# A change to a kernel

A Trainium2 kernel in Tile for eight cores. Each change is traced through the code before it is run; then its result is given, and at the end why.

## The inputs

From the reference program:

~~~python
D_MODEL = 1024
BATCH = 1
SEQ = 1024
DEPTH = 1
HEAD_DIM = 64
H_GROUP = D_MODEL // 128
W_GROUP = H_GROUP * HEAD_DIM
N_GROUPS = 3
D_MIX = N_GROUPS * W_GROUP
D_IN = N_GROUPS * 4 * W_GROUP + H_GROUP
CHUNK = 64
N_LEFT_CHUNKS = 8
BAND = (N_LEFT_CHUNKS + 1) * CHUNK
REL_CLIP = 128
Q_BLOCK = 128
EPS = 1e-6
kernel_name = "hymba_style_sb_chunk_fox_hybrid"
_drawn_inputs = setup_float32
def setup_float32(seed: int = 0) -> dict:
    key = jax.random.key(0)
    ks = jax.random.split(key, 10)
    f32 = jnp.float32
    x = jax.random.normal(ks[0], (BATCH, SEQ, D_MODEL), f32)
    norm_g = 1.0 + 0.02 * jax.random.normal(ks[1], (DEPTH, D_MODEL), f32)
    w_in = jax.random.normal(ks[2], (DEPTH, D_MODEL, D_IN), f32) * D_MODEL ** -0.5
    b_forget = 3.0 + 0.5 * jax.random.normal(ks[3], (DEPTH, H_GROUP), f32)
    q_norm_ch = 1.0 + 0.02 * jax.random.normal(ks[4], (DEPTH, HEAD_DIM), f32)
    k_norm_ch = 1.0 + 0.02 * jax.random.normal(ks[5], (DEPTH, HEAD_DIM), f32)
    q_norm_fox = 1.0 + 0.02 * jax.random.normal(ks[6], (DEPTH, HEAD_DIM), f32)
    k_norm_fox = 1.0 + 0.02 * jax.random.normal(ks[7], (DEPTH, HEAD_DIM), f32)
    rel_bias = 0.5 * jax.random.normal(ks[8], (DEPTH, H_GROUP, 2 * REL_CLIP + 1), f32)
    w_out = jax.random.normal(ks[9], (DEPTH, D_MIX, D_MODEL), f32) * D_MIX ** -0.5
    return {"x": x, "norm_g": norm_g, "w_in": w_in, "b_forget": b_forget,
            "q_norm_ch": q_norm_ch, "k_norm_ch": k_norm_ch,
            "q_norm_fox": q_norm_fox, "k_norm_fox": k_norm_fox,
            "rel_bias": rel_bias, "w_out": w_out}
def setup_float32(seed=0):
    import zlib
    import numpy as np
    out = dict(_drawn_inputs(seed))
    spreads = {}
    factors = {'norm_g': 6.671,
     'q_norm_ch': 8.0,
     'k_norm_ch': 8.0,
     'q_norm_fox': 8.0,
     'k_norm_fox': 8.0,
     'rel_bias': 3.834}
    for name, (base, spread) in spreads.items():
        noise = np.random.default_rng([zlib.crc32(name.encode()), seed]).standard_normal(out[name].shape)
        drawn = base * np.exp(spread * noise) if base else spread * noise
        out[name] = __import__('jax').numpy.asarray(drawn.astype(out[name].dtype))
    for name, factor in factors.items():
        out[name] = (out[name] * factor).astype(out[name].dtype)
    return out
def setup_inputs():
    return {k: jnp.asarray(v).astype(jnp.bfloat16) for k, v in setup_float32(0).items()}
~~~

## The kernel

This version passes the check below.

~~~python
import concourse.bass as bass
import concourse.tile as tile
from concourse import mybir
from concourse import replica_groups as rgs
BF = mybir.dt.bfloat16
FH = mybir.dt.float16
F32 = mybir.dt.float32
ALU = mybir.AluOpType
ACT = mybir.ActivationFunctionType
AX = mybir.AxisListType
NEG = -1.0e30
def input_shard_spec():
    return {}
def kernel(tc, ins, outs):
    nc = tc.nc
    x, w_in, w_out = ins["x"], ins["w_in"], ins["w_out"]
    out = outs[0]
    pid = nc.partition_id()
    S, D, NB = 1024, 1024, 8
    import contextlib
    with contextlib.ExitStack() as ctx:
        ctx.enter_context(nc.allow_non_contiguous_dma(reason="small strided parameter loads"))
        const = ctx.enter_context(tc.tile_pool(name="const", bufs=1))
        work = ctx.enter_context(tc.tile_pool(name="work", bufs=2))
        ps = ctx.enter_context(tc.tile_pool(name="ps", bufs=6, space=bass.MemoryType.PSUM))
        dram = ctx.enter_context(tc.tile_pool(name="dram", bufs=1, space=bass.MemoryType.DRAM))
        ET = mybir.EngineType
        MAN = {ET.Activation, ET.DVE, ET.PE, ET.Pool}
        ctx.enter_context(tc.manual_schedule(engines=MAN))
        def pst():
            return ps.tile([128, 512], F32, name="ps")
        def ptt(dt):
            return ps.tile([128, 1024], dt, name="pt", tag="pt", bufs=2)
        xall = const.tile([128, NB, D], BF, name="xall")
        xn = [xall[:, b, :] for b in range(NB)]
        wq = const.tile([128, 8, 129], BF, name="wq")
        wn = const.tile([128, 8, 256], BF, name="wn")
        wv = const.tile([128, 8, 384], BF, name="wv")
        def load_x(b, eng):
            eng.dma_start(out=xn[b], in_=x[0, b * 128:(b + 1) * 128, :])
        def load_w(dst, sec, n):
            col = pid * n + sec * 512
            nc.sync.dma_start(out=dst, in_=w_in[0, :, bass.ds(col, n)].rearrange("(k p) c -> p k c", p=128))
        gcol_b = const.tile([128, 8], BF, name="gcol_b")
        rb = const.tile([1, 257], BF, name="rb")
        load_x(0, nc.scalar)
        nc.scalar.dma_start(out=gcol_b[:], in_=ins["norm_g"][0, :].rearrange("(k p) -> p k", p=128))
        load_x(1, nc.scalar)
        load_x(2, nc.scalar)
        load_w(wq[:, :, 0:64], 0, 64)
        load_w(wq[:, :, 64:128], 1, 64)
        load_w(wq[:, :, 128:129], 12, 1)
        bfg_b = const.tile([128, 1], BF, name="bfg_b")
        nc.sync.dma_start(out=bfg_b[:], in_=ins["b_forget"][0:1, bass.ds(pid, 1)].to_broadcast([128, 1]))
        for b in range(3, 8):
            load_x(b, nc.sync)
        nc.sync.dma_start(out=rb[:], in_=ins["rel_bias"][0, bass.ds(pid, 1), :])
        for j, sec in enumerate((4, 5, 8, 9)):
            load_w(wn[:, :, 64 * j:64 * j + 64], sec, 64)
        gn_b = const.tile([128, 3], BF, name="gn_b")
        colv = lambda a: ins[a][0, :].rearrange("(p o) -> p o", o=1)
        nc.sync.dma_start(out=gn_b[0:64, 0:1], in_=colv("q_norm_ch"))
        nc.sync.dma_start(out=gn_b[64:128, 0:1], in_=colv("k_norm_ch"))
        nc.sync.dma_start(out=gn_b[0:64, 1:2], in_=colv("q_norm_fox"))
        nc.sync.dma_start(out=gn_b[0:64, 2:3], in_=colv("k_norm_fox"))
        for g in range(3):
            load_w(wv[:, :, 64 * g:64 * g + 64], 4 * g + 2, 64)
        for g in range(3):
            load_w(wv[:, :, 192 + 64 * g:192 + 64 * g + 64], 4 * g + 3, 64)
        def tri(name, dt, val_on, val_off, op, base, cm, step):
            t = const.tile([128, 128], dt, name=name)
            nc.gpsimd.memset(t[:], val_on)
            nc.gpsimd.affine_select(out=t[:], in_=t[:], pattern=[[step, 128]], compare_op=op,
                                    fill=val_off, base=base, channel_multiplier=cm)
            return t
        idb = tri("idb", BF, 1.0, 0.0, ALU.is_equal, 0, 1, -1)
        mhalf = const.tile([128, 4], F32, name="mhalf")
        nc.gpsimd.memset(mhalf[:], -0.5)
        warm = const.tile([128, 512], BF, name="warm")
        nc.vector.memset(warm[:], 0.0)
        idh = const.tile([128, 128], FH, name="idh")
        nc.vector.tensor_copy(idh[:], idb[:])
        gcol = const.tile([128, 8], F32, name="gcol")
        for _ in range(7):
            p = pst()
            nc.tensor.matmul(p[:], warm[:, 0:128], warm[:], start=True, stop=True)
        hT = const.tile([128, 8, S], BF, name="hT")
        ss = const.tile([128, 8], F32, name="ss")
        rr = const.tile([128, 8], F32, name="rr")
        rh = const.tile([128, 8], F32, name="rh")
        e64 = const.tile([128, 8], F32, name="e64")
        ms = const.tile([128, 8], F32, name="ms")
        def stats(b):
            sq = work.tile([128, D], BF, name="sqx")
            c = slice(b, b + 1)
            nc.scalar.activation(sq[:], xn[b], ACT.Square, accum_out=ss[:, c])
        def stats1(b):
            c = slice(b, b + 1)
            nc.gpsimd.tensor_scalar(ms[:, c], ss[:, c], 1.0 / D, 1e-6, op0=ALU.mult, op1=ALU.add)
            nc.gpsimd.tensor_tensor(rr[:, c], ms[:, c], mhalf[:, 0:1], op=ALU.pow)
        def stats2():
            nc.gpsimd.tensor_scalar(e64[:], ms[:], 64e-6, None, op0=ALU.mult)
            nc.gpsimd.tensor_scalar(rh[:], rr[:], 0.5, None, op0=ALU.mult)
        def xT(b):
            p = ptt(BF)
            for k in range(8):
                nc.tensor.transpose(p[:, k * 128:(k + 1) * 128], xn[b][:, k * 128:(k + 1) * 128], idb[:])
            nc.vector.tensor_copy(hT[:, :, b * 128:(b + 1) * 128], p[:].rearrange("p (k t) -> p k t", k=8))
        wqs = const.tile([128, 8, 129], FH, name="wqs")
        wns = const.tile([128, 8, 256], FH, name="wns")
        wvs = const.tile([128, 8, 384], FH, name="wvs")
        def scale_w(dst, src, ks=range(8), eng=None):
            for k in ks:
                if eng is None:
                    nc.vector.tensor_scalar(dst[:, k, :], src[:, k, :], gcol[:, k:k + 1], None, op0=ALU.mult)
                else:
                    eng.activation(dst[:, k, :], src[:, k, :], ACT.Copy, scale=gcol[:, k:k + 1])
        qk = {n: const.tile([66, S], FH, name=n) for n in ("qS", "kS", "qC", "kC", "qF", "kF")}
        qS, kS, qC, kC, qF, kF = (qk[n] for n in ("qS", "kS", "qC", "kC", "qF", "kF"))
        nS = [const.tile([128, 128], FH, name=f"nS{b}") for b in range(2)]
        fb = const.tile([128, 8], F32, name="fb")
        fl = const.tile([128, 8], F32, name="fl")
        bfg = const.tile([128, 1], F32, name="bfg")
        vv = const.tile([128, 8, 3, 64], BF, name="vv")
        sg = const.tile([128, 8, 192], F32, name="sg")
        pS = {}
        def proj_sb(b):
            p = pst()
            for k in range(8):
                nc.tensor.matmul(p[:, 0:129], hT[:, k, b * 128:(b + 1) * 128], wqs[:, k, :],
                                 start=(k == 0), stop=(k == 7))
            n = work.tile([128, 128], FH, name="nS", bufs=4)
            nc.vector.tensor_scalar(n[:], p[:, 0:128], rr[:, b:b + 1], None, op0=ALU.mult)
            nc.scalar.activation(fb[:, b:b + 1], p[:, 128:129], ACT.Identity, scale=rr[:, b:b + 1], bias=bfg[:])
            pS[b] = n
        def sb_T(b):
            pt = pst()
            pv_ = pt[:].bitcast(FH) if hasattr(pt[:], "bitcast") else pt[:]
            for j in range(2):
                nc.tensor.transpose(pv_[:, j * 128:(j + 1) * 128], pS[b + j][:], idh[:])
            cs = slice(b * 128, (b + 2) * 128)
            nc.vector.tensor_scalar(qS[0:64, cs], pv_[0:64, 0:256], 0.125, None, op0=ALU.mult)
            nc.scalar.activation(kS[0:64, cs], pv_[64:128, 0:256], ACT.Copy)
        pre = const.tile([128, 8], F32, name="fpre")
        zero8 = const.tile([128, 8], F32, name="zero8")
        def fox_scan():
            nc.scalar.activation(fl[:], fb[:], ACT.Softplus, scale=-1.0)
            nc.vector.memset(pre[:, 0:1], 0.0)
            nc.vector.tensor_tensor_scan(pre[:, 1:8], fl[:, 0:7], zero8[:, 0:7], 0.0, op0=ALU.add, op1=ALU.add)
        def fox_cum():
            p = pst()
            nc.tensor.matmul(p[:, 0:8], ucum[:], fl[:], start=True, stop=False)
            nc.tensor.matmul(p[:, 0:8], onesf[:], pre[:], start=False, stop=True)
            nc.vector.tensor_copy(nn[:, :, 258], p[:, 0:8])
            nc.vector.tensor_tensor(nn[:, :, 259], p[:, 0:8], nn[:, :, 258], op=ALU.subtract)
        st = {}
        nn = const.tile([128, 8, 260], FH, name="nn")
        def proj_norm(b):
            p = pst()
            for k in range(8):
                nc.tensor.matmul(p[:, 0:256], hT[:, k, b * 128:(b + 1) * 128], wns[:, k, :],
                                 start=(k == 0), stop=(k == 7))
            sq = work.tile([128, 256], F32, name="sqh")
            nc.scalar.activation(sq[:], p[:, 0:256], ACT.Square)
            st["q", b] = (p, sq)
        def norm_red(b):
            p, sq = st["q", b]
            r = work.tile([128, 8], F32, name="rsh", bufs=4)
            nc.vector.tensor_reduce(r[:, 0:4], sq[:].rearrange("p (g c) -> p g c", g=4), axis=AX.X, op=ALU.add)
            nc.gpsimd.tensor_scalar(r[:, 4:8], r[:, 0:4], e64[:, b:b + 1], None, op0=ALU.add)
            nc.gpsimd.tensor_tensor(r[:, 4:8], r[:, 4:8], mhalf[:], op=ALU.pow)
            st["n", b] = (p, r)
        def norm_mul(b):
            p, r = st["n", b]
            n = nn[:, b, :]
            bc = lambda c: r[:, c:c + 2].unsqueeze(2).to_broadcast([128, 2, 64])
            nc.vector.tensor_tensor(n[:, 0:128].rearrange("p (g c) -> p g c", g=2),
                                    p[:, 0:128].rearrange("p (g c) -> p g c", g=2), bc(4), op=ALU.mult)
            nc.vector.tensor_tensor(n[:, 128:260].rearrange("p (g c) -> p g c", g=2)[:, :, 0:64],
                                    p[:, 128:256].rearrange("p (g c) -> p g c", g=2), bc(6), op=ALU.mult)
        pN = {}
        def norm_T(b):
            n = nn[:, b, :]
            j = b % 2
            if j == 0:
                pN[b // 2] = (ptt(FH), ptt(FH))
            pc, pf = pN[b // 2]
            nc.tensor.transpose(pc[:, j * 128:(j + 1) * 128], n[:, 0:128], idh[:])
            nc.tensor.transpose(pf[0:66, j * 128:(j + 1) * 128], n[:, 128:194], idh[:])
            nc.tensor.transpose(pf[0:66, 256 + j * 128:256 + (j + 1) * 128], n[:, 194:260], idh[:])
        def norm_ev(b):
            pc, pf = pN[b // 2]
            cs = slice((b - 1) * 128, (b + 1) * 128)
            nc.scalar.activation(qC[0:64, cs], pc[0:64, 0:256], ACT.Copy, scale=gn[0:64, 0:1])
            nc.scalar.activation(kC[0:64, cs], pc[64:128, 0:256], ACT.Copy, scale=gn[64:128, 0:1])
            nc.vector.tensor_scalar(qF[:, cs], pf[0:66, 0:256], gn[0:66, 1:2], None, op0=ALU.mult)
            nc.vector.tensor_scalar(kF[:, cs], pf[0:66, 256:512], gn[0:66, 2:3], None, op0=ALU.mult)
        def proj_v(b):
            p = pst()
            for k in range(8):
                nc.tensor.matmul(p[:, 0:384], hT[:, k, b * 128:(b + 1) * 128], wvs[:, k, :],
                                 start=(k == 0), stop=(k == 7))
            nc.vector.tensor_scalar(vv[:, b, :, :].rearrange("p g c -> p (g c)"), p[:, 0:192], rr[:, b:b + 1], None,
                                    op0=ALU.mult)
            gr = work.tile([128, 192], F32, name="gr", bufs=3)
            nc.scalar.activation(gr[:], p[:, 192:384], ACT.Copy, scale=rh[:, b:b + 1])
            st["g", b] = gr
        def gate(b):
            gr = st["g", b]
            th = work.tile([128, 192], F32, name="th")
            nc.scalar.activation(th[:], gr[:], ACT.Tanh)
            nc.vector.scalar_tensor_tensor(sg[:, b, :], th[:], 1.0, gr[:], op0=ALU.add, op1=ALU.mult)
        def c0_of(hf, kb):
            return max(0, kb * 128 - hf * 512)
        nkb = lambda hf: 4 * hf + 4
        lp, ap_ = {}, {}
        for hf in range(2):
            lp[hf] = const.tile([128, nkb(hf), 512], BF, name=f"lp{hf}")
            ap_[hf] = const.tile([128, nkb(hf), 512], BF, name=f"ap{hf}")
        wsb = ap_
        def sb_soft(hf, kb):
            c0 = c0_of(hf, kb)
            p = pst()
            q0 = hf * 512
            nc.tensor.matmul(p[:, c0:512], kS[:, kb * 128:(kb + 1) * 128], qS[:, q0 + c0:q0 + 512],
                             start=True, stop=True)
            nc.scalar.activation(lp[hf][:, kb, c0:512], p[:, c0:512], ACT.Softplus)
            nc.scalar.activation(ap_[hf][:, kb, c0:512], p[:, c0:512], ACT.Softplus, scale=-1.0)
            if kb >= 4 * hf:
                d = lp[hf][:, kb, c0:c0 + 128]
                nc.gpsimd.affine_select(out=d, in_=d, pattern=[[1, 128]], compare_op=ALU.is_gt,
                                        fill=0.0, base=0, channel_multiplier=-1)
        sufs = {hf: const.tile([128, nkb(hf), 512], BF, name=f"suf{hf}") for hf in range(2)}
        def sb_suf(hf, kb):
            if kb == 0:
                return
            ns = sufs[hf]
            c0 = c0_of(hf, kb)
            if kb == nkb(hf) - 1:
                nc.vector.tensor_copy(ns[:, kb, c0:512], lp[hf][:, kb, c0:512])
            else:
                cp = c0_of(hf, kb + 1)
                nc.vector.tensor_tensor(ns[:, kb, cp:512], ns[:, kb + 1, cp:512], lp[hf][:, kb, cp:512], op=ALU.add)
                if cp > c0:
                    nc.vector.tensor_copy(ns[:, kb, c0:cp], lp[hf][:, kb, c0:cp])
        def sb_w(hf, kb):
            last = kb == nkb(hf) - 1
            c0 = c0_of(hf, kb)
            p = pst()
            nc.tensor.matmul(p[:, c0:512], idb[:], ap_[hf][:, kb, c0:512], start=True, stop=False)
            nc.tensor.matmul(p[:, c0:512], ustr[:], lp[hf][:, kb, c0:512], start=False, stop=last)
            if not last:
                cp = c0_of(hf, kb + 1)
                nc.tensor.matmul(p[:, cp:512], onesb[:], sufs[hf][:, kb + 1, cp:512], start=False, stop=True)
            nc.scalar.activation(wsb[hf][:, kb, c0:512], p[:, c0:512], ACT.Exp, scale=-1.0)
            if kb >= 4 * hf:
                d = wsb[hf][:, kb, c0:c0 + 128]
                nc.gpsimd.affine_select(out=d, in_=d, pattern=[[1, 128]], compare_op=ALU.is_gt,
                                        fill=0.0, base=0, channel_multiplier=-1)
        def chunks_of(i, fox):
            if fox:
                return [list(range(c, min(c + 4, i + 1))) for c in range(0, i + 1, 4)]
            lo = max(0, i - 4)
            if i - lo == 4:
                return [[lo], list(range(lo + 1, i + 1))]
            return [list(range(lo, i + 1))]
        def att_z(i, fox):
            kt, qt = (kF, qF) if fox else (kC, qC)
            ch = chunks_of(i, fox)
            m = work.tile([128, 4], F32, name="mx", bufs=6)
            tiles = []
            for ci, bl in enumerate(ch):
                n = len(bl) * 128
                p = pst()
                adds = []
                for j, kb in enumerate(bl):
                    d = i - kb
                    cs = slice(j * 128, (j + 1) * 128)
                    if fox:
                        if d == 0:
                            adds.append((cs, idb[:], mc_qk[:]))
                    elif d == 1:
                        adds.append((slice(j * 128, (j + 2) * 128), idh[:], bb[:]))
                    elif d == 0 and j == 0:
                        adds.append((cs, idh[:], bb[:, 128:256]))
                    elif d == 4:
                        adds.append((cs, idb[:], mh4[:]))
                nc.tensor.matmul(p[:, 0:n], qt[:, i * 128:(i + 1) * 128], kt[:, bl[0] * 128:bl[0] * 128 + n],
                                 start=True, stop=not adds)
                for ai, (cs, l, r) in enumerate(adds):
                    nc.tensor.matmul(p[:, cs], l, r, start=False, stop=ai == len(adds) - 1)
                nc.vector.tensor_reduce(m[:, ci:ci + 1], p[:, 0:n], axis=AX.X, op=ALU.max, negate=True)
                tiles.append((p, n))
            if len(ch) == 2:
                nc.vector.tensor_tensor(m[:, 0:1], m[:, 0:1], m[:, 1:2], op=ALU.min)
            st[i, fox] = (m, tiles)
        den = const.tile([128, 8, 2], F32, name="den")
        def att_e(i, fox):
            m, tiles = st[i, fox]
            pr = work.tile([128, 1024], BF, name="pr", bufs=3)
            d = den[:, i, (1 if fox else 0):(2 if fox else 1)]
            o = 0
            for ci, (p, n) in enumerate(tiles):
                acc = d if ci == 0 else m[:, 2:3]
                nc.scalar.activation(pr[:, o:o + n], p[:, 0:n], ACT.Exp, bias=m[:, 0:1], accum_out=acc)
                o += n
            st["e", i, fox] = (pr, o, m, len(tiles))
        def att_t(i, fox):
            pr, o, m, nt = st["e", i, fox]
            d = den[:, i, (1 if fox else 0):(2 if fox else 1)]
            pt = ptt(BF)
            for j in range(o // 128):
                nc.tensor.transpose(pt[:, j * 128:(j + 1) * 128], pr[:, j * 128:(j + 1) * 128], idb[:])
            pT = work.tile([128, 1024], BF, name="pT", bufs=4)
            if fox:
                nc.vector.tensor_copy(pT[:, 0:o], pt[:, 0:o])
            else:
                nc.scalar.activation(pT[:, 0:o], pt[:, 0:o], ACT.Copy)
            if nt == 2:
                nc.vector.tensor_tensor(d, d, m[:, 2:3], op=ALU.add)
            nc.vector.reciprocal(d, d)
            gg = sg[:, i, (128 if fox else 64):(192 if fox else 128)]
            nc.gpsimd.tensor_scalar(gg, gg, d, None, op0=ALU.mult)
            st[i, fox] = pT
        PIECES = [[0, 1, 2, 3], [4, 5], [6, 7]]
        piece_of = {i: (pi, pc.index(i)) for pi, pc in enumerate(PIECES) for i in pc}
        mixed = [const.tile([128, len(pc), 192], BF, name=f"mixed{pi}") for pi, pc in enumerate(PIECES)]
        def pv(i):
            hf = i // 4
            cs = slice((i - 4 * hf) * 128, (i + 1 - 4 * hf) * 128)
            p = pst()
            for kb in range(i + 1):
                nc.tensor.matmul(p[:, 0:64], wsb[hf][:, kb, cs], vv[:, kb, 0, :], start=(kb == 0), stop=(kb == i))
            for fox in (False, True):
                pT = st[i, fox]
                lo = 0 if fox else max(0, i - 4)
                oc = slice(128, 192) if fox else slice(64, 128)
                for kb in range(lo, i + 1):
                    nc.tensor.matmul(p[:, oc], pT[:, (kb - lo) * 128:(kb - lo + 1) * 128],
                                     vv[:, kb, 2 if fox else 1, :], start=(kb == lo), stop=(kb == i))
            pi, j = piece_of[i]
            nc.vector.tensor_tensor(mixed[pi][:, j, :], p[:, 0:192], sg[:, i, :], op=ALU.mult)
        wo = const.tile([128, 12, D], BF, name="wo")
        ng = [8 // len(pc) for pc in PIECES]
        xr = [const.tile([128, 1024 // g], BF, name=f"xr{pi}") for pi, g in enumerate(ng)]
        recv = [const.tile([16 * len(pc), 8, 192], BF, name=f"recv{pi}") for pi, pc in enumerate(PIECES)]
        oall = [xall[:, pc[0]:pc[0] + len(pc), :].rearrange("p a n -> p (a n)").rearrange("p (r f) -> p r f", r=8)
                for pc in PIECES]
        RG = [list(range(8))]
        def late_loads():
            for g in range(3):
                for b2 in range(2):
                    i0 = 3 * b2 + g
                    t0, h = i0 // 2, i0 % 2
                    src = w_out[0, g * 512:(g + 1) * 512, :].rearrange("(a b c) n -> b c a n", b=2, c=64)
                    nc.sync.dma_start(out=wo[h * 64:h * 64 + 64, t0:t0 + 10:3, :], in_=src[b2])
            for pi, pc in enumerate(PIECES):
                w = 1024 // ng[pi]
                n = 16 * len(pc)
                for g in range(ng[pi]):
                    xs = x[0, pc[0] * 128:(pc[-1] + 1) * 128, g * w:(g + 1) * w].rearrange("(m r) f -> r m f", r=8)
                    nc.sync.dma_start(out=xr[pi][g * n:(g + 1) * n, :],
                                      in_=xs[bass.ds(pid, 1)].rearrange("o m f -> (o m) f"))
        def exchange(pi):
            with tc.collective(replica_groups=RG, shared_outs=[recv[pi][:]], sems=1, stream=f"a{pi}") as cc:
                (s0,) = cc.sems
                inc = cc.remote_dma_broadcast_einops(recv[pi][:], mixed[pi][:], remote_sem=s0,
                                                     rearrange="R (p S) b f -> S (b p) R f", sizes={"S": 8})
                cc.wait_inc(s0, inc, acquire=[recv[pi][:]])
        mTs = {}
        def out_T(pi):
            M = 16 * len(PIECES[pi])
            rv = recv[pi][:].rearrange("p r f -> p (r f)")
            mTs[pi] = []
            for h in range(2):
                p = ptt(BF)
                mT = const.tile([128, 6, M], BF, name=f"mT{pi}{h}")
                for t in range(6):
                    c = (6 * h + t) * 128
                    nc.tensor.transpose(p[:, t * M:(t + 1) * M], rv[:, c:c + 128], idb[0:M, 0:M])
                if h == 0:
                    nc.vector.tensor_copy(mT[:].rearrange("p t m -> p (t m)"), p[:, 0:6 * M])
                else:
                    nc.scalar.activation(mT[:].rearrange("p t m -> p (t m)"), p[:, 0:6 * M], ACT.Copy)
                mTs[pi].append(mT)
        def out_proj(pi):
            M = 16 * len(PIECES[pi])
            G, W = ng[pi], 1024 // ng[pi]
            ob = const.tile([128, W], BF, name=f"ob{pi}")
            pp = pst()
            for t in range(12):
                for n in range(G):
                    nc.tensor.matmul(pp[M * n:M * n + M, 0:W], mTs[pi][t // 6][:, t % 6, :], wo[:, t, n * W:(n + 1) * W],
                                     start=(t == 0), stop=(t == 11), tile_position=(0, M * n))
            nc.vector.tensor_tensor(ob[:], pp[:, 0:W], xr[pi][:], op=ALU.add)
            return ob
        def gather(pi, ob):
            with tc.collective(replica_groups=RG, shared_outs=[oall[pi]], sems=1, stream=f"g{pi}") as cc:
                (s1,) = cc.sems
                for arm in tc.SwitchCoreId([ET.Pool], n=128):
                    rank = arm.logical % 8
                    base = arm.logical - rank
                    phys = [rgs.logical_to_physical_core_id(base + r, arm.node_id_4) for r in range(8)]
                    to = rgs.PhysicalAddress.from_phys(phys[0], node_id=arm.node_id_4)
                    masks = [rgs.get_dma_mask_from_physical(p, phys[0]) for p in phys]
                    cc.remote_dma(oall[pi][:, rank, :], ob[:], remote_sem=s1, pid=to.pnc, routing_id=to.rid,
                                  dma_engine_mask=masks[rank])
                    if rank == 0:
                        cc.wait_inc(s1, sum(bin(m).count("1") for m in masks), acquire=[oall[pi]])
            pc = PIECES[pi]
            W = 1024 // ng[pi]
            n = 16 * len(pc)
            for g in range(ng[pi]):
                eng = nc.sync if g % 2 == 0 or pi < 2 else nc.scalar
                eng.dma_start(out=out[0, pc[0] * 128:(pc[-1] + 1) * 128, g * W:(g + 1) * W]
                              .rearrange("(m r) f -> m r f", r=8),
                              in_=oall[pi][g * n:(g + 1) * n, :, :])
        def ctri(t, val_on, val_off, op, base, cm, step):
            nc.gpsimd.memset(t[:], val_on)
            nc.gpsimd.affine_select(out=t[:], in_=t[:], pattern=[[step, 128]], compare_op=op,
                                    fill=val_off, base=base, channel_multiplier=cm)
        ustr = const.tile([128, 128], BF, name="ustr")
        ucum = const.tile([128, 128], F32, name="ucum")
        onesf = const.tile([128, 128], F32, name="onesf")
        onesb = const.tile([128, 128], BF, name="onesb")
        flip = const.tile([128, 128], FH, name="flip")
        mc_qk = const.tile([128, 128], BF, name="mc_qk")
        mh4 = const.tile([128, 128], BF, name="mh4")
        gn = const.tile([128, 3], F32, name="gn")
        rbc = const.tile([1, 1], F32, name="rbc")
        ext = const.tile([1, 512], FH, name="ext")
        extd = dram.tile([1, 512], FH, name="extd")
        tt = const.tile([128, 256], FH, name="tt")
        bb = const.tile([128, 256], FH, name="bb")
        nc.vector.memset(ext[:], 0.0)
        for n in ("qS", "kS", "qC", "kC"):
            nc.vector.memset(qk[n][64:66, :], 0.0)
        build = [
            lambda: ctri(ustr, 1.0, 0.0, ALU.is_gt, 0, 1, -1),
            lambda: ctri(ucum, 1.0 / 64, 0.0, ALU.is_ge, 0, -1, 1),
            lambda: (nc.gpsimd.memset(onesf[:], 1.0 / 64), nc.gpsimd.memset(onesb[:], 1.0)),
            lambda: nc.gpsimd.memset(nn[:, :, 192:194], 64.0),
            lambda: nc.gpsimd.memset(gn[64:66, 1:3], 1.0),
            lambda: ctri(flip, 1.0, 0.0, ALU.is_equal, -127, 1, 1),
            lambda: ctri(mc_qk, 0.0, NEG, ALU.is_ge, 0, 1, -1),
            lambda: (nc.gpsimd.memset(mh4[:], 0.0), nc.gpsimd.memset(mh4[64:128, 0:64], NEG)),
        ]
        def load_bias():
            nc.vector.tensor_copy(rbc[:], rb[:, 256:257])
            nc.vector.tensor_scalar(ext[:, 0:257], rb[:], rbc[:], None, op0=ALU.subtract)
            nc.sync.dma_start(out=extd[:], in_=ext[:])
            e0 = extd[0:1, 1:2]
            nc.sync.dma_start(out=tt[:], in_=bass.AP(tensor=e0.tensor, offset=e0.offset, ap=[[1, 128], [1, 256]]))
        def build_bb():
            p = pst()
            nc.tensor.matmul(p[:, 0:128], tt[:, 128:256], flip[:], start=True, stop=True)
            nc.tensor.matmul(p[:, 128:256], tt[:, 0:128], flip[:], start=True, stop=True)
            nc.vector.tensor_copy(bb[:], p[:, 0:256])
            nc.vector.memset(bb[0:64, 192:256], -60000.0)
        def gains():
            nc.vector.tensor_copy(gn[0:64, 0:2], gn_b[0:64, 0:2])
            nc.vector.tensor_scalar(gn[64:128, 0:1], gn_b[64:128, 0:1], 8.0, None, op0=ALU.mult)
            nc.vector.tensor_scalar(gn[0:64, 2:3], gn_b[0:64, 2:3], 8.0, None, op0=ALU.mult)
        soft0 = [(0, kb) for kb in range(3, -1, -1)]
        soft1 = [(1, kb) for kb in range(7, -1, -1)]
        scr = const.tile([1, 2], F32, name="scr")
        for b in range(4):
            stats(b)
        for b in range(8):
            xT(b)
            stats1(b)
            build[b]()
            if b + 4 < 8:
                stats(b + 4)
            if b == 1:
                nc.vector.tensor_copy(gcol[:], gcol_b[:])
                scale_w(wqs, wq)
                nc.vector.tensor_copy(bfg[:], bfg_b[:])
            if b == 3:
                nc.scalar.activation(scr[:, 0:1], bfg[0:1, :], ACT.Softplus)
            if b >= 2:
                proj_sb(b - 2)
            if b in (5, 7):
                sb_T(b - 5)
        stats2()
        proj_sb(6)
        proj_sb(7)
        scale_w(wns, wn)
        sb_soft(*soft0[0])
        sb_soft(*soft0[1])
        sb_T(4)
        proj_norm(0)
        norm_red(0)
        sb_T(6)
        load_bias()
        late_loads()
        nc.vector.memset(zero8[:], 0.0)
        gains()
        fox_scan()
        sb_suf(*soft0[0])
        sb_suf(*soft0[1])
        proj_norm(1)
        norm_red(1)
        sb_soft(*soft0[2])
        sb_soft(*soft0[3])
        fox_cum()
        pend = [soft0[2], soft0[3]]
        for u in range(2, 11):
            if u < 10:
                norm_mul(u - 2)
            if u < 8:
                proj_norm(u)
            elif u < 10:
                proj_v(u - 8)
            else:
                build_bb()
            if u < 10:
                norm_T(u - 2)
                sb_soft(*soft1[u - 2])
            if u % 2 == 1 and u < 10:
                norm_ev(u - 2)
            if u < 8:
                norm_red(u)
            for h in pend:
                sb_suf(*h)
            pend = [soft1[u - 2]] if u < 10 else []
            if 3 <= u < 7:
                scale_w(wvs, wv, [2 * u - 6, 2 * u - 5])
        nc.scalar.activation(scr[:, 1:2], scr[:, 0:1], ACT.Exp)
        units = [(i, fox) for i in range(8) for fox in (False, True)]
        V = lambda b: (lambda: proj_v(b))
        W = lambda hf, kb: (lambda: sb_w(hf, kb))
        G = lambda b: (lambda: gate(b))
        P = lambda i: (lambda: pv(i))
        X = lambda pi: (lambda: exchange(pi))
        def OM(pi):
            return lambda: gather(pi, out_proj(pi))
        OT = lambda pi: (lambda: out_T(pi))
        fill = {
            0: [G(0), G(1), W(0, 3), W(0, 2), W(0, 1), W(0, 0)],
            1: [V(2)],
            2: [V(3), G(2)],
            3: [P(0), W(1, 7), W(1, 6), W(1, 5), W(1, 4)],
            4: [V(4), G(3)],
            5: [P(1), W(1, 3), W(1, 2)],
            6: [V(5), G(4)],
            7: [P(2), W(1, 1), W(1, 0)],
            8: [V(6), G(5)],
            9: [P(3), X(0)],
            10: [V(7), G(6)],
            11: [P(4), OT(0)],
            12: [OM(0), G(7)],
            13: [P(5), X(1)],
            14: [],
            15: [P(6)],
        }
        att_z(*units[0])
        for u, un in enumerate(units):
            att_e(*un)
            if u + 1 < len(units):
                att_z(*units[u + 1])
            for f in fill[u]:
                f()
            att_t(*un)
        pv(7)
        exchange(2)
        out_T(1)
        OM(1)()
        out_T(2)
        OM(2)()
~~~

## The check

Each version is built for the chip and then run in the instruction-level simulator with its race detector on. The run must end, and the outputs must be finite and agree with the reference within bounds. A version can fail by a data race, a semaphore race, a deadlock, NaN or inf, wrong values, a read of memory that it has not written, or a refusal by the build. The simulator fills memory that was never written with NaN and refuses most reads of bytes that still belong to an earlier tile. Tile gives a tile its slot at its first write; tiles of one tag take their slots in the order in which the code first writes them, while other ready work may be reordered; a deadlock over slots is found when the kernel is built.

## Change 1, to the kernel above

~~~diff
--- before.py
+++ after.py
@@ -311,22 +311,23 @@
             pt = ptt(BF)
             for j in range(o // 128):
                 nc.tensor.transpose(pt[:, j * 128:(j + 1) * 128], pr[:, j * 128:(j + 1) * 128], idb[:])
+            if nt == 2:
+                nc.vector.tensor_tensor(d, d, m[:, 2:3], op=ALU.add)
+            nc.vector.reciprocal(d, d)
             pT = work.tile([128, 1024], BF, name="pT", bufs=4)
             if fox:
                 nc.vector.tensor_copy(pT[:, 0:o], pt[:, 0:o])
             else:
                 nc.scalar.activation(pT[:, 0:o], pt[:, 0:o], ACT.Copy)
-            if nt == 2:
-                nc.vector.tensor_tensor(d, d, m[:, 2:3], op=ALU.add)
-            nc.vector.reciprocal(d, d)
-            gg = sg[:, i, (128 if fox else 64):(192 if fox else 128)]
-            nc.gpsimd.tensor_scalar(gg, gg, d, None, op0=ALU.mult)
             st[i, fox] = pT
-        PIECES = [[0, 1, 2, 3], [4, 5], [6, 7]]
+        PIECES = [[4, 5], [6, 7], [2, 3], [0, 1]]
         piece_of = {i: (pi, pc.index(i)) for pi, pc in enumerate(PIECES) for i in pc}
         mixed = [const.tile([128, len(pc), 192], BF, name=f"mixed{pi}") for pi, pc in enumerate(PIECES)]
         def pv(i):
             hf = i // 4
+            for g in range(2):
+                gg = sg[:, i, 64 + 64 * g:128 + 64 * g]
+                nc.gpsimd.tensor_scalar(gg, gg, den[:, i, g:g + 1], None, op0=ALU.mult)
             cs = slice((i - 4 * hf) * 128, (i + 1 - 4 * hf) * 128)
             p = pst()
             for kb in range(i + 1):
@@ -527,7 +528,7 @@
             if 3 <= u < 7:
                 scale_w(wvs, wv, [2 * u - 6, 2 * u - 5])
         nc.scalar.activation(scr[:, 1:2], scr[:, 0:1], ACT.Exp)
-        units = [(i, fox) for i in range(8) for fox in (False, True)]
+        units = [(i, fox) for i in (4, 5, 6, 7, 3, 2, 1, 0) for fox in (False, True)]
         V = lambda b: (lambda: proj_v(b))
         W = lambda hf, kb: (lambda: sb_w(hf, kb))
         G = lambda b: (lambda: gate(b))
@@ -537,22 +538,22 @@
             return lambda: gather(pi, out_proj(pi))
         OT = lambda pi: (lambda: out_T(pi))
         fill = {
-            0: [G(0), G(1), W(0, 3), W(0, 2), W(0, 1), W(0, 0)],
-            1: [V(2)],
-            2: [V(3), G(2)],
-            3: [P(0), W(1, 7), W(1, 6), W(1, 5), W(1, 4)],
-            4: [V(4), G(3)],
-            5: [P(1), W(1, 3), W(1, 2)],
-            6: [V(5), G(4)],
-            7: [P(2), W(1, 1), W(1, 0)],
-            8: [V(6), G(5)],
-            9: [P(3), X(0)],
-            10: [V(7), G(6)],
-            11: [P(4), OT(0)],
-            12: [OM(0), G(7)],
-            13: [P(5), X(1)],
+            0: [G(0), G(1), W(1, 7), W(1, 6), W(1, 5), W(1, 4), V(2)],
+            1: [V(3), G(2), W(1, 3), W(1, 2)],
+            2: [V(4), G(3), W(1, 1), W(1, 0)],
+            3: [G(4), V(5), P(4)],
+            4: [V(6), G(5)],
+            5: [P(5), X(0), G(6), V(7)],
+            6: [W(0, 3), W(0, 2), G(7)],
+            7: [P(6), W(0, 1), W(0, 0)],
+            8: [OT(0)],
+            9: [P(7), X(1), OM(0)],
+            10: [],
+            11: [P(3), OT(1)],
+            12: [OM(1)],
+            13: [P(2), X(2)],
             14: [],
-            15: [P(6)],
+            15: [P(1)],
         }
         att_z(*units[0])
         for u, un in enumerate(units):
@@ -562,9 +563,9 @@
             for f in fill[u]:
                 f()
             att_t(*un)
-        pv(7)
-        exchange(2)
-        out_T(1)
-        OM(1)()
+        pv(0)
+        exchange(3)
         out_T(2)
         OM(2)()
+        out_T(3)
+        OM(3)()
~~~

### Trace

1. The diff, hunk by hunk.
 - `att_t`: the `d` add and `nc.vector.reciprocal(d, d)` move ahead of the `pT` evacuation. The Pool multiply of `sg` by `d` leaves.
 - `PIECES` becomes `[[4, 5], [6, 7], [2, 3], [0, 1]]`: four pieces of two blocks. This resizes `mixed`, `xr`, `recv`, `mT`, `ob` and the `oall` views, and there are four `a` and four `g` streams.
 - `pv` gains two Pool multiplies on `sg[:, i, 64 + 64 * g:128 + 64 * g]` by `den[:, i, g:g + 1]`.
 - `units` goes 4, 5, 6, 7, 3, 2, 1, 0.
 - `fill` is rewritten, touching tags `ps`, `pt`, `gr`, `th`, `pT`.
 - The tail becomes `pv(0)`, `exchange(3)`, then pieces 2 and 3.

2. Normalization. The old slice for fox was `128:192` with `den[:, i, 1:2]`, and for chunk `64:128` with column 0. The new g=0 and g=1 give the same pairs, each multiplied once. The operands are SBUF F32 with a `[128,1]` scalar, the same form that Pool ran before. Is `den` already inverted at `pv`? Units 0 and 1 are block 4, and `P(4)` is in fill[3], after `att_t` of both. Block 7 is u=6,7 with `P(7)` in fill[9]. Block 1 is u=12,13 with `P(1)` in fill[15]. `pv(0)` follows u=15. Every pair is inverted first.

3. The moved add. `nt == 2` reads `m[:, 2:3]`, written by `att_e` through `acc` for the second chunk. For i=4 the chunks are [0] and [1..4], and fox has [0..3] and [4]: two tiles each. For i<4 there is one tile. Moving the add ahead of the copy changes no operand.

4. Is every `sg` row gated before its `pv`? Gates: G0,G1 fill 0; G2 fill 1; G3 fill 2; G4 fill 3 before `P(4)`; G5 fill 4; G6 fill 5; G7 fill 6. `P(5)` is in fill 5, `P(6)` in 7, `P(7)` in 9, the rest later. Each gate follows its `proj_v`: V2 fill 0, V3 fill 1, V4 fill 2, V5 fill 3, V6 fill 4, V7 fill 5. All gates come in time.

5. Operands of `pv`. `P(4)` reads `vv` 0..4, and V4 is in fill 2. It reads `wsb[1][:, 0..4, 0:128]`; W(1,7..4) are in fill 0, W(1,3..2) in fill 1, W(1,1..0) in fill 2, and `c0_of(1,4)` is 0, so the columns exist. `P(7)` reads kb=7 at columns 384:512, where c0=384. `P(3)` in fill 11 needs W(0,·) from fills 6 and 7. `sb_w` reads `sufs` and `lp`, finished in the loop to u=10. No unwritten bytes.

6. First attention unit. `att_z(4, False)` reads `qC` block 4 and `kC` 0..4. `norm_ev(7)` at u=9 has written all columns; `build_bb` ran at u=10; `mh4` and `mc_qk` were built at b=6 and 7. The adds fall as before: `mh4` on block 0, `bb` on columns 256:512 of the second tile.

7. Slots of `pT`, four. The fifth first write is at u=4; unit 0's tile was last read in `P(4)`, fill 3. At u=6 unit 2's tile has been read in `P(5)`, fill 5. u=8 needs `P(6)`, fill 7; u=10 needs `P(7)`, fill 9; u=12 needs `P(3)`, fill 11; u=14 needs `P(2)`, fill 13. Each release precedes in program order.

8. Slots of `gr`, three. V3 needs G0; V4 needs G1 (fill 0); V5 needs G2 (fill 1); V6 needs G3; V7 needs G4. All earlier. `pr` lives from `att_e` to `att_t` of one unit. In `att_t` and `out_T` the `pt` tiles are evacuated where they are made, and `out_T` uses two in turn.

9. Slots of `ps`, six. Could fill[0] jam? `att_z(units[1])` is (4, True): two tiles held until the next `att_e`. Then four W and one V make five more first writes, seven in all. A strict rotation would hand the V the first held bank, read only by an ACT instruction behind V's own `gr` copy: a cycle. However, slots come from a pool of free slots: the held pair leaves four, and each W tile is freed by its own Exp. The fifth fill tile takes a freed W bank. On that rule it closes. Largest live set elsewhere: two z tiles plus one, so no jam.

10. Piece geometry. Two blocks give ng=4, W=256, M=32; `recv` is [32, 8, 192]; the einops splits 128 as p=16, S=8 and (b p)=32. `oall` is 2x1024 viewed as 8x256. Output rows are 512:768, 768:1024, 256:512, 0:256: each once. `piece_of` gives j 0 or 1 with ascending blocks. `out_proj` writes partitions 32n:32n+32, with `tile_position=(0, 32n)`. The Trainium skill, on PSUM, has `start` clear bits per bank and 32-partition quadrant, so four open groups in different quadrants do not disturb each other.

11. Readiness of exchanges. X(0) in fill 5 follows P4, P5; X(1) in fill 9 follows P6, P7; X(2) in fill 13 follows P3, P2; `exchange(3)` follows P1, P0. OT(0) fill 8 and OM(0) fill 9; OT(1) fill 11 and OM(1) fill 12; the tail does 2 then 3. Every `mTs` entry exists before `out_proj`.

12. Can collectives block each other? The order on every core is X0, X1, g0, g1, X2, X3, g2, g3, with separate stream names and a semaphore each. A Pool wait in Xk needs only program-earlier work, this core's and its peers'. With `pi < 2` false, piece 2 puts output DMAs on ACT before `out_T(3)`'s ACT copy. That DMA waits for gather 2, which needs peers' `ob2`; X(3) was issued earlier on every core. No cycle back to core 0's later ACT work.

13. `oall` over `xall`: gather 0 lands on blocks 4 and 5, whose readers `stats` and `xT` ended in the projection phase; residuals come from `xr`. The `collective` declares it in `shared_outs`, as an ordered access.

14. Space. `mixed` 3072, `xr` 2048, `mT` 3072 and `ob` 2048 bytes per partition stay equal. `recv` goes 9216 to 12288. const comes to about 174.5 KB and work 25.6 KB, near 200,000 bytes against about 212,992 usable. The margin is about 12 KB, and padding of the small tiles does not consume it.

15. Weighing. No data, index or space fault was found. The riskiest new access is V(2)'s PSUM tile in fill[0], the fifth behind two held score tiles; the free-slot allocation closes it, and a rotating one would deadlock. The forecast is a pass, with deadlock the residual risk.

Verdict before the run: it passes the check (chance of passing: 80 in 100).

### Result

The version passed the check.

## Why change 1 passed

A near version read memory that it had not written, or went out of bounds:

~~~text
concourse.bass_interp.WorkerFailure: Worker process crashed during simulation: 1 (exit code 1), 2 (exit code 1), 3 (exit code 1), 4 (exit code 1), 5 (exit code 1), 6 (exit code 1), 7 (exit code 1), 8 (exit code 1)
Worker 1 raised RuntimeError: Attempt to read data for sbuf tensor sg_195 (id: 38) accessed memory that's uninitialized
(The other workers' errors are in this exception's `raised`, and on stderr.)
~~~

From that version to this one:

~~~diff
--- before.py
+++ after.py
@@ -315,6 +315,4 @@
                 nc.vector.tensor_tensor(d, d, m[:, 2:3], op=ALU.add)
             nc.vector.reciprocal(d, d)
-            gg = sg[:, i, (128 if fox else 64):(192 if fox else 128)]
-            nc.gpsimd.tensor_scalar(gg, gg, d, None, op0=ALU.mult)
             pT = work.tile([128, 1024], BF, name="pT", bufs=4)
             if fox:
@@ -328,4 +326,7 @@
         def pv(i):
             hf = i // 4
+            for g in range(2):
+                gg = sg[:, i, 64 + 64 * g:128 + 64 * g]
+                nc.gpsimd.tensor_scalar(gg, gg, den[:, i, g:g + 1], None, op0=ALU.mult)
             cs = slice((i - 4 * hf) * 128, (i + 1 - 4 * hf) * 128)
             p = pst()
@@ -541,7 +542,7 @@
             1: [V(3), G(2), W(1, 3), W(1, 2)],
             2: [V(4), G(3), W(1, 1), W(1, 0)],
-            3: [V(5), P(4), G(4)],
+            3: [G(4), V(5), P(4)],
             4: [V(6), G(5)],
-            5: [P(5), X(0), V(7), G(6)],
+            5: [P(5), X(0), G(6), V(7)],
             6: [W(0, 3), W(0, 2), G(7)],
             7: [P(6), W(0, 1), W(0, 0)],
~~~

The easiest place to break is the order of writers and readers on `sg`. `gate(b)` is the first writer of row b, and the new `units` order starts at block 4, whose gate `G(4)` runs only in `fill[3]`.

The near version kept `nc.gpsimd.tensor_scalar(gg, gg, d, None, op0=ALU.mult)` in `att_t`. Unit 0 is (4, False), so that Pool line read `sg[:, 4, 64:128]` at u=0, three fills before the gate. Its message, an uninitialized read of `sg_195`, names no instruction; this read is the first of an ungated row in code order. Rows 4, 5 and 6 were all read early there, at u=0 to 4, and its `fill[3]` also put `P(4)` ahead of `G(4)`.

This version multiplies inside `pv`, by `den[:, i, g:g + 1]`, and puts `G(4)` first in `fill[3]`. Gates 4 to 7 sit in fills 3 to 6, their `pv` in fills 3, 5, 7 and 9; every row is written before it is read. The old order passed because `G(i)` always preceded block i's `att_t`.

The deciding rule comes from the message and the stated check: in the simulator a read placed before the first write in code order finds memory that was never written, as here, or bytes that still belong to an earlier tile.

On a chip. No chip run of this version is shown, and a pass in the simulator leaves that open.

The trace in hindsight. The forecast was right. Steps 4 and 2 decided it: every gate precedes its `pv`, and `den` is inverted first. Both recount correctly.

Step 12 is inexact in "A Pool wait in Xk", if it means the wait for the arrivals: `cc.wait_inc` by default executes nothing and holds no engine; later accesses of the `acquire=` buffer `recv[pi]` wait.

Step 14 recounts: const 174,374 and work 25,568 bytes, 199,942 in all, against about 208 KiB. Its padding remark was a guess; the build settles it. Step 9 rested on free-slot allocation, not on a printed line, and the pass settles that doubt: seven `ps` tiles over six slots in `fill[0]` did not deadlock. Its "read only by an ACT instruction" is inexact: `nc.vector.tensor_reduce` in `att_z` also reads that bank, and the Exp in `att_e` is its last reader. Step 6 lists two builds out of order: `mc_qk` is `build[6]` and `mh4` is `build[7]`, which changes nothing. Step 15 ranked that risk above the `sg` order that the near version actually broke.

To carry over. When a change reorders units whose results are scaled in place, list for each row the first writer and every reader in code order, including in-place multiplies hidden in helper functions, and check that the writer comes first.
